# A change to a kernel

A Trainium2 kernel in Tile for eight cores. Each change is traced through the code before it is run; then its result is given, and at the end why.

## The inputs

From the reference program:

~~~python
D_MODEL = 1024
BATCH = 1
SEQ = 512
DEPTH = 1
HEAD_DIM = 64
NSA_HEADS = D_MODEL // 2 // HEAD_DIM
NSA_KV_GROUPS = 2
CMP_BLOCK = 32
CMP_STRIDE = 16
CMP_HIDDEN = 256
SEL_BLOCK = 64
SEL_TOPN = 16
NSA_WINDOW = 512
SWA_HEADS = D_MODEL // 2 // HEAD_DIM
SWA_KV_HEADS = 2
SWA_WINDOW = 128
REL_BUCKETS = 32
REL_MAX_DIST = 128
MEM_LEN = 256
XATTN_HEADS = 4
XATTN_HEAD_DIM = D_MODEL // XATTN_HEADS
D_FF = ((8 * D_MODEL // 3 + 127) // 128) * 128
NSA_WIDTH = NSA_HEADS * HEAD_DIM
NSA_KV_WIDTH = NSA_KV_GROUPS * HEAD_DIM
SWA_WIDTH = SWA_HEADS * HEAD_DIM
SWA_KV_WIDTH = SWA_KV_HEADS * HEAD_DIM
IN_WIDTH = NSA_WIDTH + 6 * NSA_KV_WIDTH + 3 * NSA_HEADS + SWA_WIDTH + 2 * SWA_KV_WIDTH + 2 * D_MODEL
Q_BLOCK = 128
EPS = 1e-6
NEG_INF = -1e30
FORCE = 1e4
kernel_name = 'hybrid_nsa_swa_sink_macaron_layer'
~~~

The reference program's inputs, by name, type and shape, before any split over the cores:

~~~text
x: bfloat16 [1, 512, 1024]
mem: bfloat16 [1, 256, 1024]
norm_ffn1: bfloat16 [1, 1024]
w1_gate: bfloat16 [1, 1024, 2816]
w1_up: bfloat16 [1, 1024, 2816]
w1_down: bfloat16 [1, 2816, 1024]
norm_mix: bfloat16 [1, 1024]
w_in: bfloat16 [1, 1024, 4120]
cmp_pe_k: bfloat16 [1, 32, 64]
cmp_w1_k: bfloat16 [1, 2048, 256]
cmp_w2_k: bfloat16 [1, 256, 64]
cmp_pe_v: bfloat16 [1, 32, 64]
cmp_w1_v: bfloat16 [1, 2048, 256]
cmp_w2_v: bfloat16 [1, 256, 64]
attn_sinks: bfloat16 [1, 8]
rel_bias: bfloat16 [32, 16]
w_up_a: bfloat16 [1, 512, 1024]
w_up_b: bfloat16 [1, 512, 1024]
w_out: bfloat16 [1, 1024, 1024]
norm_xattn: bfloat16 [1, 1024]
norm_mem: bfloat16 [1, 1024]
w_xq: bfloat16 [1, 1024, 1024]
w_xkv: bfloat16 [1, 1024, 2048]
w_xo: bfloat16 [1, 1024, 1024]
norm_ffn2: bfloat16 [1, 1024]
w2_gate: bfloat16 [1, 1024, 2816]
w2_up: bfloat16 [1, 1024, 2816]
w2_down: bfloat16 [1, 2816, 1024]
norm_final: bfloat16 [1024]
~~~

## The kernel

This version passes the check below. Parts that the changes do not touch are left out, as marked.

~~~python
import math
from contextlib import ExitStack
import numpy as np
import ml_dtypes
import concourse.bass as bass
from concourse import mybir
BF = mybir.dt.bfloat16
F32 = mybir.dt.float32
H = mybir.dt.float16
ACT = mybir.ActivationFunctionType
ALU = mybir.AluOpType
AX = mybir.AxisListType
GROUPS = [list(range(8))]
ALL = ("core_a", "core_b", "hbm")
D = 1024
EPS = 1e-6
NEG = -1e30
TABW = 1024
FS = 64.0
def input_shard_spec():
    return {
        "w1_gate": (None, None, ALL),
# ... lines 23 to 32 left out
def _bucket(d):
    d = np.maximum(d, 0)
    dm = np.maximum(d, 1).astype(np.float32)
    large = 16 + (np.log(dm / np.float32(16)) / np.float32(math.log(8.0)) * 16).astype(np.int32)
    large = np.minimum(large, 31)
    return np.where(d < 16, d, large)
def _tables():
    bf = ml_dtypes.bfloat16
# ... lines 41 to 60 left out
    cst = np.concatenate([np.eye(128), np.kron(np.eye(4), np.eye(32)[::-1]), rep.reshape(128, 256), sel.reshape(128, 24)], axis=1)
    return one.reshape(8, 33, 2 * TABW).astype(bf), cst.astype(bf), cv.astype(bf)
def kernel(tc, ins, outs):
    nc = tc.nc
    V, A, PE, G, SP = nc.vector, nc.scalar, nc.tensor, nc.gpsimd, nc.sync
# ... lines 66 to 69 left out
    W = {k: v[0] for k, v in ins.items() if len(v.shape) == 3}
# ... lines 71 to 74 left out
    with ExitStack() as es:
        es.enter_context(tc.manual_schedule())
        sb = es.enter_context(tc.sbuf_pool(name="sb", bufs=1))
        wk = es.enter_context(tc.sbuf_pool(name="wk", bufs=2))
        dr = es.enter_context(tc.tile_pool(name="dr", bufs=1, space=bass.MemoryType.DRAM))
        pp = es.enter_context(tc.psum_pool(name="pp", bufs=6))
        pt = es.enter_context(tc.psum_pool(name="pt", bufs=2))
        def S(name, shape, dt=BF, tag=None, bufs=1):
            return sb.tile(shape, dt, name=name, tag=tag or name, bufs=bufs)
        def PS(shape, dt=F32):
            return pp.tile(shape, dt, name="ps", tag="ps")
        def PT(shape, dt=BF):
            return pt.tile(shape, dt, name="pst", tag="pst")
        def preload(f):
            A.preload_act_table(f)
        def fmaj(k):
            return W[k].rearrange("(k p) n -> p k n", p=128)
        x = ins["x"][0]
        xa = [S(f"xa{a}", [128, 2, D], tag=f"xa{a}") for a in range(2)]
# ... lines 94 to 96 left out
        A.dma_start(out=rows1[:], in_=ins["norm_ffn1"][0].rearrange("(k p) -> k p", p=128))
        SP.dma_start(out=cst[:, 0:128], in_=cst_d[:, 0:128])
        ident, idrev, rep, sel = cst[:, 0:128], cst[:, 128:256], cst[0:64, 256:512], cst[:, 512:536]
        def ffn_w(i, tag):
            t = S(f"wf{i}", [128, 8704], tag=tag)
            return (t[:, 0:2816].rearrange("p (k n) -> p k n", k=8), t[:, 2816:5632].rearrange("p (k n) -> p k n", k=8),
                    t[:, 5632:8704].rearrange("p (k n) -> p k n", k=3))
        def gu_load(i, wg, wu, h, n=4, which=(0, 1)):
            for w in which:
                wt, k = ((wg, f"w{i}_gate"), (wu, f"w{i}_up"))[w]
                SP.dma_start(out=wt[:, n * h:n * h + n, :], in_=fmaj(k)[:, n * h:n * h + n, :])
        def down_load(i, wd):
            SP.dma_start(out=wd[:, 0:2, :], in_=W[f"w{i}_down"][0:256, :].rearrange("(k p) n -> p k n", p=128))
            SP.dma_start(out=wd[0:96, 2, :], in_=W[f"w{i}_down"][256:352, :])
# ... lines 111 to 132 left out
        with nc.allow_non_contiguous_dma(reason="tiny"):
            for h in range(4):
                G.dma_start(out=sink_bf[32 * h:32 * h + 32, :], in_=bass.AP(sk.tensor, h, [[0, 32], [4, 2]]))
        xo_own = S("xown", [32, 2, D])
        SP.dma_start(out=xo_own[:], in_=x.rearrange("(a i s) d -> s i a d", a=2, s=8)[bass.ds(pid, 1)].squeeze(0))
        onehot = S("onehot", [33, 2 * TABW], tag="wxq")
# ... lines 139 to 153 left out
        fence_d = dr.tile([1, 256], BF, name="fence_d")
        fence_h = dr.tile([1, 256], H, name="fence_h")
        fence_f = dr.tile([1, 256], F32, name="fence_f")
        nf = [0]
        def fence(ap):
            SP.dma_start(out={BF: fence_d, H: fence_h, F32: fence_f}[ap.dtype][0:1, 8 * nf[0]:8 * nf[0] + 8], in_=ap)
            nf[0] += 1
        ones = S("ones", [128, 128])
# ... lines 162 to 177 left out
        def warm(n):
            ps = PT([128, 512], F32)
            for _ in range(n):
                PE.matmul(ps[:, 0:384], wmt[:, 0:128], wmt[:], start=True, stop=True)
# ... lines 182 to 190 left out
        for _ in range(4):
            PE.matmul(psz[:], wz[:, 0:128], wz[:], start=True, stop=True)
        def gcol(n):
            return gF[:, {3: 0, 1: 8, 2: 16, 4: 24, 5: 32}[n]:][:, 0:8]
        def sumsq(tiles, ss, t0, which=(0, 1)):
            for t in which:
                xx = tiles[t]
                junk = S(f"jk{nf[0]}{t0}{t}", [128, D], tag=f"jk{t % 2}")
                if t % 2 == 0:
                    A.activation(junk[:], xx, ACT.Square, accum_out=ss[:, t0 + t:t0 + t + 1])
                else:
                    V.scalar_tensor_tensor(junk[:], xx, 1.0, xx, ALU.mult, ALU.mult, accum_out=ss[:, t0 + t:t0 + t + 1])
        def rdiag(ss, n, nt, t0=0):
            rt = S(f"rt{n}", [128, nt], F32)
            A.activation(rt[:], ss, ACT.Sqrt, bias=epst[:], scale=1.0 / D)
            rr = S(f"rr{n}", [128, nt], F32)
            V.reciprocal(rr[:], rt[:])
            dg = [wk.tile([128, 128], H, name=f"dg{t}", tag=f"dg{t}", bufs=1) for t in range(t0, t0 + nt)]
            for t in range(nt):
                V.tensor_scalar(dg[t][:], ident, rr[:, t:t + 1], None, ALU.mult)
            return dg
        gps1 = PT([128, 8])
        PE.transpose(gps1[:], rows1[:], ident[0:8, 0:8])
# ... lines 214 to 217 left out
        NV = 5
        def xpose(a):
            for t in range(2):
                pv, pa = PS([128, NV, 128], BF), (PT if a else PS)([128, 8 - NV, 128], BF)
                for ft in range(8):
                    PE.transpose((pv[:, ft, :] if ft < NV else pa[:, ft - NV, :]), xa[a][:, t, 128 * ft:128 * ft + 128], ident)
                hv = hT[a].rearrange("p k (r t q) -> p t k q r", r=4, t=2)[:, t]
                for lo, hi in ([(0, 2), (2, NV)] if a == 0 and t == 1 else [(0, NV)]):
                    V.tensor_tensor(hv[:, lo:hi], pv[:, lo:hi].rearrange("p k (q r) -> p k q r", r=4),
                                    g1F[:, lo:hi].unsqueeze(2).unsqueeze(3).to_broadcast([128, hi - lo, 32, 4]), ALU.mult)
                for ft in range(NV, 8):
                    A.activation(hv[:, ft], pa[:, ft - NV, :].rearrange("p (q r) -> p q r", r=4), ACT.Copy, scale=g1F[:, ft:ft + 1])
        sizes = [128, 128, 96]
        act = [None, None]
        def gate_up(wg, wu, mov, ms, hooks=()):
            pg = {m: PS([128, 2, 256]) for m in ms}
            for k in range(8):
                if k >= 2 and k - 2 < len(hooks):
                    hooks[k - 2]()
                for m in ms:
                    for j, wt in enumerate((wg, wu)):
                        PE.matmul(pg[m][:sizes[m], j, :], wt[:, k, 128 * m:128 * m + sizes[m]], mov(k),
                                  start=(k == 0 and j == 0), stop=(k == 7), skip_group_check=True)
            return pg
        def silu(a, pg, ms, rb=None):
            zts, sgs = {}, {}
            for m in ms:
                z = sizes[m]
                sgs[m] = wk.tile([128, 256], H, name="sg", tag="sg", bufs=3)
                gate = pg[m][:z, 0, :]
                if rb is not None:
                    zts[m] = wk.tile([128, 2, 256], H, name="zt", tag="zt", bufs=3)
                    V.tensor_tensor(zts[m][:z].rearrange("p j (r i) -> p j r i", r=8), pg[m][:z].rearrange("p j (r i) -> p j r i", r=8),
                                    rb[:z].unsqueeze(1).to_broadcast([z, 2, 8, 32]), ALU.mult)
                    gate = zts[m][:z, 0, :]
                A.activation(sgs[m][:z], gate, ACT.Silu)
            for m in ms:
                z = sizes[m]
                up = pg[m][:z, 1, :] if rb is None else zts[m][:z, 1, :]
                V.scalar_tensor_tensor(act[a][:z, m, :], up, 0.5 / FS, sgs[m][:z], ALU.mult, ALU.mult)
        def down_mm(a, wd, fts):
            pss = [PS([128, 2, 256]) for _ in range(len(fts) // 2)]
            for ks in ((0, 1), (2,)):
                for n, ft in enumerate(fts):
                    for kk in ks:
                        PE.matmul(pss[n // 2][:, n % 2, :], wd[:sizes[kk], kk, 128 * ft:128 * ft + 128], act[a][:sizes[kk], kk, :],
                                  start=(kk == 0 and n % 2 == 0), stop=(kk == 2), skip_group_check=True)
            return pss
        def down_out(part, pss, nft=4):
            for n, ps in enumerate(pss):
                w = min(2, nft - 2 * n)
                dst = part[:, :, 2 * n:2 * n + w, :].rearrange("p s f i -> p f s i")
                src = ps[:, 0:w].rearrange("p f (s i) -> p f s i", s=8)
                if n % 2 == 0:
                    A.copy(dst, src)
                else:
                    V.tensor_copy(dst, src)
        def down_all(wd, split):
            tiles = [[PS([128, 2, 256]) for _ in range((n + 1) // 2)] for n in split]
            where = [(p, n) for p in range(2) for n in range(split[p])]
            for ks in ((0, 1), (2,)):
                for ft, (p, n) in enumerate(where):
                    for kk in ks:
                        PE.matmul(tiles[p][n // 2][:, n % 2, :], wd[:sizes[kk], kk, 128 * ft:128 * ft + 128], act[1][:sizes[kk], kk, :],
                                  start=(kk == 0 and n % 2 == 0), stop=(kk == 2), skip_group_check=True)
            return tiles
        def a2a(cc, recv, part, n):
            return cc.remote_dma_broadcast_einops(recv, part[:].rearrange("p s f i -> p s (f i)"),
                                                  remote_sem=cc.sems[n], rearrange="R p S f -> S p R f")
        def new_act(i):
            for a in range(2):
                act[a] = S(f"act{i}{a}", [128, 3, 256], H, tag=f"act{a}")
            last = i == 2 and [S("part2_10", [128, 8, 5, 32], H, tag="hT"), S("part2_11", [128, 8, 3, 32], H, tag="part11")]
            return [[S(f"part{i}_{a}{p}", [128, 8, 4, 32], H, tag=f"part{a}{p}") for p in range(2)] if i == 1 or a == 0 else last
                    for a in range(2)]
        def rsum(recv, first=None, res=None, cutf=4):
# ... lines 294 to 304 left out
            for p in range(2):
                for q in range(8):
                    PE.matmul(out[p][:].rearrange("p f i -> p (f i)"), id32[:], recv[p][:, q, :],
                              start=False, stop=(q == 7), skip_group_check=True)
            return out
        tab = S("tab", [8, 2, TABW], tag="wxo")
        tabd = dr.tile([8, 2, TABW], BF, name="tabd")
        NK = [256, 512]
# ... lines 313 to 316 left out
        def mid_consts():
            gps = PT([128, 44])
            PE.transpose(gps[:], rows[:], ident[0:44, 0:44])
            V.tensor_copy(gT[:], gps[:])
            G.tensor_copy(gF[:, 0:8], gT[:, 0:8])
            G.tensor_scalar(gF[:, 8:16], gT[:, 8:16], 1.0 / 16, None, ALU.mult)
            G.tensor_scalar(gF[:, 16:24], gT[:, 16:24], 1.0 / 32, None, ALU.mult)
            G.tensor_scalar(gF[:, 24:32], gT[:, 24:32], 1.0 / 16, None, ALU.mult)
            G.tensor_scalar(gF[:, 32:40], gT[:, 32:40], 1.0 / 64, None, ALU.mult)
            G.tensor_copy(kcS[:, :, :, 62], gT[:, 40:44].rearrange("p (j m) -> p j m", j=2))
            G.memset(kcS[:, :, :, 63], 0.0)
        def mid_tab(w, hh):
            ps = PT([8, 512], F32)
            PE.matmul(ps[:], relp[:, 8 * w:8 * w + 8],
                      onehot[:, w * TABW + 512 * hh:w * TABW + 512 * hh + 512], start=True, stop=True)
            A.copy(tab[:, w, 512 * hh:512 * hh + 512], ps[:])
# ... lines 333 to 335 left out
        G.tensor_copy(idh[:], ident)
        G.tensor_scalar(id32[:], ident, FS, None, ALU.mult)
        xpose(0)
        part = new_act(1)
        rrb = S("rrb", [128, 2, 256], F32, tag="kmg")
        def stats(a, which=(0, 1)):
            sumsq([xa[a][:, t, :] for t in range(2)], ss0, 2 * a, which)
        def spread(a):
            psr = PT([128, 2, 128], F32)
            for t in range(2):
                PE.matmul(psr[:, t, :], onesh[:], dgs[2 * a + t][:], start=True, stop=True, skip_group_check=True)
            (A.copy if a else V.tensor_copy)(rrb[:, a, :].rearrange("p (r t q) -> p t q r", r=4, t=2), psr[:].rearrange("p t (q r) -> p t q r", r=4))
        def second():
            stats(1, (0,))
            xpose(1)
            stats(1, (1,))
            dgs.extend(rdiag(ss0[:, 2:4], 1, 2, 2))
            preload(ACT.Silu)
# ... lines 354 to 363 left out
        va = [S(f"va{a}", [128, 3, 2, 128], H) for a in range(2)]
        h2 = S("h2", [128, 2, 8, 32], H, tag="hh", bufs=2)
        x1h = S("x1h", [128, 8, 64], H)
        kmg = S("kmg", [128, 8, 128], H)
# ... lines 368 to 374 left out
        if True:
# ... lines 376 to 378 left out
            AI = {(0, 0): 0, (1, 0): 1, (0, 1): 10, (1, 1): 11}
            def down(a, wd, part, p):
                pss = down_mm(a, wd, [4 * p + f for f in range(4)])
                down_out(part[a][p], pss)
                n = AI[a, p]
                inc[n] = a2a(cc, rv[a][p][:], part[a][p], n)
            def get(a):
                for p in range(2):
                    cc.wait_inc(cc.sems[AI[a, p]], inc[AI[a, p]], acquire=[rv[a][p][:]])
# ... lines 388 to 406 left out
            def kvraw(a):
                ps = rsum(rv[a], xo_own[:, a, :])
                sq = wk.tile([128, 8, 32], BF, name="sq", tag="sq", bufs=1)
                for p in range(2):
                    sl = slice(4 * p, 4 * p + 4)
                    V.tensor_tensor(hr[a][p][:], ps[p][:], gcol(1)[:, sl].unsqueeze(2).to_broadcast([128, 4, 32]), ALU.mult)
                    A.activation(sq[:, sl, :], ps[p][:], ACT.Square)
                return ps, sq
            kowns = []
            def kproj(a, sq, nxt=None):
                psk = PS([128, 5, 32])
                for k0 in (0, 4):
                    for j, (wt, c0) in enumerate(cols):
                        for k in range(k0, k0 + 4):
                            PE.matmul(psk[:, j, :], wt[:, k, c0:c0 + 128], hr[a][k // 4][:, k % 4, :], start=(k == 0 and j == 0), stop=(k == 7),
                                      skip_group_check=True)
                    if k0 == 0:
                        psn = PT([128, 32], F32)
                        for k in range(8):
                            PE.matmul(psn[:], ones[:], sq[:, k, :], start=(k == 0), stop=(k == 7))
                rt = wk.tile([128, 32], F32, name="frt", tag="frt")
                A.activation(rt[:], psn[:], ACT.Sqrt, bias=epss[:, 0:1], scale=1.0 / (256 * D))
                if nxt is not None:
                    preload(nxt)
                rr = wk.tile([128, 32], F32, name="frr", tag="frr")
                V.reciprocal(rr[:], rt[:])
                kown = wk.tile([128, 160], H, name="kown", tag="kown")
                V.tensor_tensor(kown[:].rearrange("p (j i) -> p j i", j=5), psk[:], rr[:].unsqueeze(1).to_broadcast([128, 5, 32]), ALU.mult)
                kowns.append(kown)
                inc[2 + 2 * a] = cc.remote_dma_broadcast_einops(ka[:, a], kown[:], remote_sem=cc.sems[2 + 2 * a], repeat="R p f -> S p R f")
                for p in range(2):
                    V.tensor_tensor(h2[:, a, 4 * p:4 * p + 4, :], hr[a][p][:], rr[:].unsqueeze(1).to_broadcast([128, 4, 32]), ALU.mult)
            def vproj(a):
                psv = PS([96, 128])
                for k in range(8):
                    for j, (wt, c0) in enumerate([(wAB, 896), (wAB, 1152), (wC, 664)]):
                        PE.matmul(psv[32 * j:32 * j + 32, :], h2[:, a, k, :], wt[:, k, c0:c0 + 128], start=(k == 0), stop=(k == 7),
                                  skip_group_check=True)
                vown = wk.tile([96, 128], H, name="vown", tag="vown")
                A.copy(vown[:], psv[:])
                inc[3 + 2 * a] = cc.remote_dma_broadcast_einops(va[a][:].rearrange("p t b c -> p (t b) c"), vown[:],
                                                                remote_sem=cc.sems[3 + 2 * a],
                                                                repeat="R (x i) c -> S (i R) x c", sizes={"i": 16, "x": 6})
            def keep(a, ps):
                for p in range(2):
                    A.activation(x1h[:, 4 * p:4 * p + 4, 32 * a:32 * a + 32], ps[p][:], ACT.Copy, scale=2.0)
# ... lines 453 to 470 left out
            def mem_t(fts):
                for ft in fts:
                    ps = PS([128, 256])
                    for t in range(2):
                        PE.matmul(ps[:, 128 * t:128 * t + 128], memt[t][:, 128 * ft:128 * ft + 128], dg3[t][:], start=True, stop=True)
                    if ft % 2:
                        A.activation(wmf[1][:, aoff[ft // 2]], ps[:], ACT.Copy, scale=gcol(3)[:, ft:ft + 1])
                    else:
                        V.tensor_scalar(wmf[0][:, voff[ft // 2]], ps[:], gcol(3)[:, ft:ft + 1], None, ALU.mult)
            kvo = S("kvo", [128, 512], H)
            def mem_k():
                ps = PS([128, 256])
                for k in range(8):
                    PE.matmul(ps[:], wm[k % 2][:, 0, k // 2, 0:128], wm[k % 2][:, 1, k // 2, :], start=(k == 0), stop=(k == 7))
                A.copy(kvo[:, 0:256], ps[:])
            def mem_v(ps, t):
                for k in range(4 * t, 4 * t + 4):
                    PE.matmul(ps[:], wm[k % 2][:, 0, k // 2, 128:256], wm[k % 2][:, 1, k // 2, :], start=(k == 0), stop=(k == 7))
# ... lines 489 to 511 left out
        def qproj(q, wt, c0):
            psq = PS([128, 4, 64])
            for m in range(4):
                for g in range(2):
                    for k in range(8):
                        PE.matmul(psq[64 * g:64 * g + 64, m, :], wt[:, k, c0 + 256 * g + 64 * m:c0 + 256 * g + 64 * m + 64], h2[:, :, k, :],
                                  start=(k == 0), stop=(k == 7))
            V.tensor_scalar(q[:], psq[:].rearrange("p m (a i) -> p a m i", a=2), 0.125, None, ALU.mult)
        fence(kowns[1][0:1, 0:8])
        gates16 = gall.rearrange("p r (j n) -> p (r j) n", j=2)
        KM = [(0, 0), (1, 0), (0, 1), (1, 1)]
        MK = [(0, 0), (0, 1), (1, 0), (1, 1)]
        def lin(wt, kk, src, order=KM, res=None, done=None, mid=None):
# ... lines 525 to 529 left out
            for n, (p, kh) in enumerate(order):
# ... lines 531 to 534 left out
                for f in range(4):
                    for k in range(4 * kh, 4 * kh + 4):
                        PE.matmul(out[p][:, f, :], wt[:, k, 512 * p + 128 * f:512 * p + 128 * f + 128], src[:, k, :],
                                  start=(res is None and k == 0 and f == 0), stop=(k == kk - 1), skip_group_check=True)
                if done is not None and 4 * kh + 4 == kk:
                    done(p, out[p])
            return out
        oTa = S("oTa", [128, 4, 64], H)
        oTb = S("oTb", [128, 4, 64], H)
        kcT = S("kcT", [128, 31], H)
        vc = S("vc", [31, 2, 64], H)
        NMT = S("nmt", [128, 4, 4], F32)
        DEN = S("dent", [128, 4, 4], F32)
        SCT = S("sct", [128, 4, 4], F32)
        def kview(g, j, k0, k1):
            for h in range(2):
                i0, i1 = max(k0 // 8, 32 * h) - 32 * h, min(k1 // 8, 32 * h + 32) - 32 * h
                if i0 < i1:
                    yield 256 * h + 8 * i0 - k0, 8 * (i1 - i0), ka[64 * g:64 * g + 64, h, :, 32 * j + i0:32 * j + i1].rearrange("p r i -> p i r")
        def stage1(u):
# ... lines 555 to 563 left out
            nm = NMT[:, hg, br:br + 1]
            V.tensor_reduce(nm, ps[:, :n], AX.X, ALU.max, negate=True)
            if br == 3:
                V.tensor_tensor(nm, nm, nsink[:, g:g + 1], ALU.min)
            P = wk.tile([128, 512], H, name="P", tag="P", bufs=3)
            A.activation(P[:, :n], ps[:, :n], ACT.Exp, bias=nm, accum_out=DEN[:, hg, br:br + 1])
            return P, n
        def stage2(u, P, n):
            nb = (n + 127) // 128
            w = min(n, 128)
            tp = PT([128, 4, 128], H)
            for b in range(nb):
                PE.transpose(tp[:w, b, :], P[:, 128 * b:128 * b + w], idh[:])
            pT = wk.tile([128, 4, 128], H, name="pT", tag="pT", bufs=3)
            if u[0] == 3 and u[1] == 0:
                A.copy(pT[:w, :nb, :], tp[:w, :nb, :])
            else:
                V.tensor_copy(pT[:w, :nb, :], tp[:w, :nb, :])
            return pT, nb
        def stage3(u, pT, nb, oo):
            br, half, g = u
            for b in range(nb):
                if br == 0:
                    n = 15 if half == 0 else 31
                    PE.matmul(oo, pT[:n, b, :], vc[:n, g, :], start=True, stop=True, skip_group_check=True)
                else:
                    kb = KB0[half] // 128 if br == 3 else 0
                    PE.matmul(oo, pT[:, b, :], va[(kb + b) // 2][:, br - 1, (kb + b) % 2, 64 * g:64 * g + 64], start=(b == 0), stop=(b == nb - 1),
                              skip_group_check=True)
        def finish(o16, half, g, oT, start=True):
            for par in range(2):
                PE.matmul(oT[64 * par:64 * par + 64, 2 * g:2 * g + 2, 32 * half:32 * half + 32], o16[:],
                          idh[:].rearrange("p (a b i) -> p b a i", a=2, b=2)[:, par], start=start, stop=True, skip_group_check=True)
        oo = [PS([128, 6, 64]) for _ in range(2)]
        P_ = {}
        def s1(u):
            P_[u] = stage1(u)
        def tr(u):
            P_[u] = stage2(u, *P_[u])
        def ov(u):
            stage3(u, *P_[u], seg(u[1], u[0], u[2]))
        def seg(half, br, g):
            return oo[1 - half if br == 3 else half][:, 2 * br - 2 + g, :]
        o16s = [wk.tile([128, 64], H, name="o16", tag="o16", bufs=4) for _ in range(4)]
        es_o = [wk.tile([128, 2], F32, name="es_o", tag="es_o", bufs=2) for _ in range(2)]
        def swa(half):
            hs = slice(2 * half, 2 * half + 2)
            es_in = wk.tile([128, 2], F32, name="es_in", tag="es_in")
            V.tensor_tensor(es_in[:], NMT[:, hs, 3], sinkf[:], ALU.add)
            A.activation(es_o[half][:], es_in[:], ACT.Exp)
        def swa_out(half):
            hs = slice(2 * half, 2 * half + 2)
            V.tensor_tensor(SCT[:, hs, 3], DEN[:, hs, 3], es_o[half][:], ALU.add)
            V.reciprocal(SCT[:, hs, 3], SCT[:, hs, 3])
            for g in range(2):
                V.tensor_scalar(o16s[2 * half + g][:], seg(half, 3, g), SCT[:, 2 * half + g, 3:4], None, ALU.mult)
        qproj(qb, wC, 24)
        psg = PS([64, 24])
        for a in range(2):
            for k in range(8):
                PE.matmul(psg[32 * a:32 * a + 32], h2[:, a, k, :], wC[:, k, 0:24], start=(k == 0), stop=(k == 7))
        V.tensor_copy(kmg[:].rearrange("p r (j i) -> p r j i", j=2)[:, :, :, 32:64], ka[:, 1, :, 0:64].rearrange("p r (j i) -> p r j i", j=2))
        s1((3, 0, 0))
        for j in range(2):
            for g in range(2):
                for p in range(2):
                    G.tensor_copy(kcS[64 * p:64 * p + 64, j, :, 31 * g:31 * g + 31],
                                  kmg[64 * g:64 * g + 64, bass.ds((pidg % 2) * 4 + p, 2, 2), bass.ds(pidg // 2 + 64 * j, 31, 2)])
        s1((3, 0, 1))
        qproj(qa, wAB, 0)
        tr((3, 0, 0))
        gth = S("gth", [64, 24], H)
        A.activation(gth[:], psg[:], ACT.Tanh, scale=0.5)
        tr((3, 0, 1))
        s1((1, 0, 0))
        ov((3, 0, 0))
        s1((1, 0, 1))
        ov((3, 0, 1))
        cpart = S("cpart", [128, 4, 64], H)
        gsh = S("gsh", [128, 8, 128], H, tag="part0")
        mkv = S("mkv", [128, 8, 512], H, tag="hT")
        gt = PS([128, 2, 24])
        for half in range(2):
            PE.matmul(gt[:, half, :], rep[:, 128 * half:128 * half + 128], gth[:], start=True, stop=True)
        s1((2, 0, 0))
        tr((1, 0, 0))
        psp = PS([128, 4, 64])
        for j in range(2):
            for ht in range(2):
                for m in range(2):
                    PE.matmul(psp[:, 2 * j + ht, :], cw1[:, j, m, 128 * ht:128 * ht + 128], kcS[:, j, m, :], start=(m == 0), stop=(m == 1))
        V.tensor_copy(cpart[:], psp[:])
        inc[8] = cc.remote_dma_broadcast_einops(cR, cpart[:].rearrange("p a (b n) -> p (a b) n", b=2), remote_sem=cc.sems[8],
                                                rearrange="R p S f -> S p R f")
        late = []
        wup = S("wup", [128, 2, 4, D], tag="r1")
        wout = S("wout", [128, 8, D], tag="w1")
        wxq = S("wxq", [128, 8, D])
        wxo = S("wxo", [128, 8, D])
        rowsl = [(wup[:, j], k, i) for j, k in ((1, "w_up_b"), (0, "w_up_a")) for i in range(4)]
        rowsl += [(wt, k, i) for wt, k in ((wout, "w_out"), (wxq, "w_xq"), (wxo, "w_xo")) for i in range(8)]
        for n in range(1, 32, 3):
            grp = rowsl[n if n > 1 else 0:n + 3]
            while grp:
                wt, k, i = grp[0]
                c = sum(1 for e in grp if e[1] == k)
                SP.dma_start(out=wt[:, i:i + c, :], in_=fmaj(k)[:, i:i + c, :])
                grp = grp[c:]
            late.append(wt[0:1, i:i + 1, 0:8])
            if n < 31:
                fence(late[-2] if n > 1 else cpart[0:1, 0, 0:8])
        w2g, w2u, w2d = ffn_w(2, "w2")
        gu_load(2, w2g, w2u, 0, 2)
        gu_load(2, w2g, w2u, 1, 2, (0,))
        gsel = S("gsel", [128, 2, 24], F32)
        for half in range(2):
            V.scalar_tensor_tensor(gsel[:, half, :], gt[:, half, :], 1.0, sel, ALU.add, ALU.mult)
        graw = S("graw", [128, 2, 6], F32)
        V.tensor_reduce(graw[:], gsel[:].rearrange("p a (b h) -> p a b h", h=4), AX.X, ALU.add)
        s1((2, 0, 1))
        tr((1, 0, 1))
        ov((1, 0, 0))
        gates = S("gates", [128, 2, 3, 2], F32)
        V.tensor_scalar(gates[:], graw[:].rearrange("p a (b g) -> p a b g", g=2), 0.5, None, ALU.mult)
        for half in range(2):
            V.tensor_scalar(gates[:, half, 0, :], gates[:, half, 0, :], cval[:, half:half + 1], None, ALU.mult)
        s1((3, 1, 0))
        tr((2, 0, 0))
        ov((1, 0, 1))
        swa(0)
        swa_out(0)
        for a in range(2):
            cc.wait_inc(cc.sems[6 + a], inc[6 + a], acquire=[hB[:, a]])
        psx = {}
        def gate_part(j, h):
            if h == 0:
                psx[j] = PS([128, 2, 8, 32])
            for k in range(4 * h, 4 * h + 4):
                PE.matmul(psx[j][:], wGs[:, k, 128 * j:128 * j + 128], hB[:, :, :, 32 * k:32 * k + 32], start=(k == 0), stop=(k == 7))
            if h == 1:
                A.activation(gsh[:, :, 64 * j:64 * j + 64].rearrange("p r (a i) -> p a r i", a=2), psx[j][:], ACT.Tanh, scale=0.5)
        gate_part(0, 0)
        s1((3, 1, 1))
        tr((2, 0, 1))
        ov((2, 0, 0))
        cc.wait_inc(cc.sems[8], inc[8], acquire=[cR])
        psm = PT([128, 32], F32)
        for q in range(8):
            PE.matmul(psm[:], idh[:], cR[:, q, :], start=(q == 0), stop=(q == 7))
        cown = S("cown", [128, 32], H)
        V.tensor_copy(cown[:], psm[:])
        inc[12] = cc.remote_dma_broadcast_einops(cG, cown[:], remote_sem=cc.sems[12], repeat="R p f -> S p R f")
        gate_part(0, 1)
        s1((1, 1, 0))
        tr((3, 1, 0))
        ov((2, 0, 1))
        cc.wait_inc(cc.sems[12], inc[12], acquire=[cG])
        s1((1, 1, 1))
        tr((3, 1, 1))
        ov((3, 1, 0))
        swa(1)
        pbias = S("pbias", [128, 4], F32)
        V.tensor_copy(pbias[:], csum[:, :, 62])
        hx = S("hx", [128, 4, 62], F32, tag="jk0")
        V.tensor_tensor(hx[:], csum[:, :, 0:62], pbias[:].unsqueeze(2).to_broadcast([128, 4, 62]), ALU.add)
        hu = S("hu", [128, 4, 62], F32, tag="jk1")
        s1((2, 1, 0))
        V.scalar_tensor_tensor(hu[:], hx[:], 0.044715, hx[:], ALU.mult, ALU.mult)
        V.scalar_tensor_tensor(hu[:], hu[:], 1.0, hx[:], ALU.add, ALU.mult)
        tr((1, 1, 0))
        hth = S("hth", [128, 4, 62], F32, tag="xown")
        A.activation(hth[:], hu[:], ACT.Tanh, scale=math.sqrt(2.0 / math.pi))
        hid = S("hid", [128, 4, 2, 31], H)
        V.scalar_tensor_tensor(hid[:].rearrange("p a g n -> p (a g n)"), hth[:].rearrange("p a n -> p (a n)"), 1.0,
                               hx[:].rearrange("p a n -> p (a n)"), ALU.add, ALU.mult)
        s1((2, 1, 1))
        ov((3, 1, 1))
        gate_part(1, 0)
        tr((1, 1, 1))
        ov((1, 1, 0))
        gate_part(1, 1)
        psc = PS([128, 31])
        for g in range(2):
            for ht in range(2):
                PE.matmul(psc[64 * g:64 * g + 64, :], cw2[:, 0, ht, :], hid[:, ht, g, :], start=(ht == 0), stop=(ht == 1))
        A.activation(kcT[:], psc[:], ACT.Copy, scale=0.5)
        psw = PS([31, 2, 64])
        for g in range(2):
            for ht in range(2):
                PE.matmul(psw[:, g, :], hid[:, 2 + ht, g, :], cw2[:, 1, ht, :], start=(ht == 0), stop=(ht == 1))
        A.activation(vc[:], psw[:], ACT.Copy, scale=0.5)
        inc[9] = cc.remote_dma_broadcast_einops(gall, gsh[:], remote_sem=cc.sems[9], rearrange="R p S f -> S p R f")
        cc.wait_inc(cc.sems[9], inc[9], acquire=[gall])
        es_c.close()
        t1s = [wk.tile([128, 64], F32, name="t1", tag="t1", bufs=4) for _ in range(4)]
        t2s = [wk.tile([128, 64], H, name="t2", tag="t2", bufs=4) for _ in range(4)]
        order = [(h, g) for h in range(2) for g in range(2)]
        def comb_a(half):
            for g in range(2):
                A.activation(t1s[2 * half + g][:], seg(half, 1, g), ACT.Copy, scale=SCT[:, 2 * half + g, 1:2])
        def comb_v(half):
            for g in range(2):
                V.scalar_tensor_tensor(t2s[2 * half + g][:], seg(half, 2, g), SCT[:, 2 * half + g, 2:3], t1s[2 * half + g][:], ALU.mult, ALU.add)
        V.reciprocal(SCT[:, :, 1:3], DEN[:, :, 1:3])
        for half in range(2):
            hs = slice(2 * half, 2 * half + 2)
            V.tensor_tensor(SCT[:, hs, 1:3], SCT[:, hs, 1:3], gates[:, half, 1:3].rearrange("p b g -> p g b"), ALU.mult)
        swa_out(1)
        tr((2, 1, 0))
        psC = [PS([128, 2, 31]) for _ in range(2)]
        PC = wk.tile([128, 4, 32], H, name="PC", tag="PC", bufs=1)
        CN = [15, 31]
        for half in range(2):
            n = CN[half]
            b0 = 512 - NK[half] + 31
            for g in range(2):
                PE.matmul(psC[g][:, half, :n], idrev, bias[0][g][:, b0:b0 + 16 * (n - 1) + 1:16], start=True, stop=False, skip_group_check=True)
                PE.matmul(psC[g][:, half, :n], qa[64 * g:64 * g + 64, half].rearrange("p m i -> p (m i)"), kcT[64 * g:64 * g + 64, :n],
                          start=False, stop=True, skip_group_check=True)
        for half in range(2):
            n = CN[half]
            for g in range(2):
                V.tensor_reduce(NMT[:, 2 * half + g, 0:1], psC[g][:, half, :n], AX.X, ALU.max, negate=True)
        for half in range(2):
            n = CN[half]
            for g in range(2):
                hg = 2 * half + g
                A.activation(PC[:, hg, :n], psC[g][:, half, :n], ACT.Exp, bias=NMT[:, hg, 0:1], accum_out=DEN[:, hg, 0:1])
        tr((2, 1, 1))
        ov((1, 1, 1))
        oTBp = PS([128, 4, 64])
        for half in range(2):
            for g in range(2):
                finish(o16s[2 * half + g], half, g, oTBp)
        V.tensor_copy(oTb[:], oTBp[:])
        ov((2, 1, 0))
        ov((2, 1, 1))
        comb_a(0)
        comb_a(1)
        psv2 = PS([128, 256])
        mem_v(psv2, 0)
        V.reciprocal(SCT[:, :, 0], DEN[:, :, 0])
        V.tensor_tensor(SCT[:, :, 0].rearrange("p (a g) -> p a g", a=2), SCT[:, :, 0].rearrange("p (a g) -> p a g", a=2), gates[:, :, 0], ALU.mult)
        comb_v(0)
        tpC = PT([128, 4, 128], H)
        pTC = wk.tile([32, 4, 128], H, name="pTC", tag="pTC", bufs=1)
        for half in range(2):
            for g in range(2):
                PE.transpose(tpC[:CN[half], 2 * half + g, :], PC[:, 2 * half + g, :CN[half]], idh[:])
        V.tensor_copy(pTC[:15, 0:2, :], tpC[:15, 0:2, :])
        V.tensor_copy(pTC[:31, 2:4, :], tpC[:31, 2:4, :])
        comb_v(1)
        mem_v(psv2, 1)
        ooC = [PS([128, 2, 64]) for _ in range(2)]
        o16c = [wk.tile([128, 64], H, name="o16", tag="o16", bufs=4) for _ in range(4)]
        for g in range(2):
            for half in range(2):
                PE.matmul(ooC[g][:, half, :], pTC[:CN[half], 2 * half + g, :], vc[:CN[half], g, :], start=True, stop=True,
                          skip_group_check=True)
        for g in range(2):
            for half in range(2):
                hg = 2 * half + g
                if g:
                    V.tensor_scalar(o16c[hg][:], ooC[g][:, half, :], SCT[:, hg, 0:1], None, ALU.mult)
                else:
                    A.activation(o16c[hg][:], ooC[g][:, half, :], ACT.Copy, scale=SCT[:, hg, 0:1])
        A.copy(kvo[:, 256:512], psv2[:])
        preload(ACT.Sqrt)
        with tc.collective(replica_groups=GROUPS, shared_outs=[mkv[:]], sems=1) as cc:
            i2 = cc.remote_dma_broadcast_einops(mkv[:], kvo[:], remote_sem=cc.sems[0], repeat="R p f -> S p R f")
            cc.wait_inc(cc.sems[0], i2, acquire=[mkv[:]])
        mg = [S(f"mg{j}", [128, 8, 64], H) for j in range(2)]
        oTAp = []
        def last_o(p, ps):
            if p:
                return
            oTAp.append(PS([128, 4, 64]))
            for n, (h, g) in enumerate(order):
                finish(t2s[2 * h + g], h, g, oTAp[0], n == 0)
            for h, g in order:
                finish(o16c[2 * h + g], h, g, oTAp[0], False)
            V.tensor_copy(oTa[:], oTAp[0][:])
        psb = lin(wup[:, 1], 4, oTb, KM, None, last_o)
        for p in range(2):
            sl = slice(4 * p, 4 * p + 4)
            V.scalar_tensor_tensor(mg[1][:, sl, :], gates16[:, 8 + 4 * p:12 + 4 * p, :], 1.0, psb[p][:], ALU.add, ALU.mult)
        psa = lin(wup[:, 0], 4, oTa)
        mrg = S("mrg", [128, 8, 64], H)
        for p in range(2):
            sl = slice(4 * p, 4 * p + 4)
            V.scalar_tensor_tensor(mg[0][:, sl, :], gates16[:, sl, :], 1.0, psa[p][:], ALU.add, ALU.mult)
            V.tensor_tensor(mrg[:, sl, :], mg[0][:, sl, :], mg[1][:, sl, :], ALU.add)
        x2h = S("x2h", [128, 8, 64], H)
        x3h = S("x3h", [128, 8, 64], H)
        xg2 = S("xg2", [128, 8, 64], H, tag="hh", bufs=2)
        sq2 = wk.tile([128, 8, 64], BF, name="sq", tag="sq", bufs=1)
        def out2(p, ps):
            sl = slice(4 * p, 4 * p + 4)
            V.tensor_tensor(xg2[:, sl, :], ps[:], gcol(2)[:, sl].unsqueeze(2).to_broadcast([128, 4, 64]), ALU.mult)
            A.activation(sq2[:, sl, :], ps[:], ACT.Square, scale=0.5)
        ps2 = lin(wout, 8, mrg, MK, x1h, out2)
        xrt = S("xrt", [128, 2], F32)
        def stat2():
            psr = PT([128, 1], F32)
            for c in range(2):
                for k in range(8):
                    PE.matmul(psr[64 * c:64 * c + 64, :], sq2[:, k, :], ones[:, 0:1], start=(k == 0), stop=(k == 7))
            A.activation(xrt[:, 0:1], psr[:], ACT.Sqrt, bias=epst[:], scale=1.0 / D)
            preload(ACT.Exp)
            V.reciprocal(xrt[:, 1:2], xrt[:, 0:1])
# ... lines 874 to 876 left out
        def scores(p):
            pss.append(PS([128, 256]))
            for hd in (2 * p, 2 * p + 1):
                for k in range(2):
                    PE.matmul(pss[p][64 * (hd % 2):64 * (hd % 2) + 64, :], qx[p][:, 2 * (hd % 2) + k, :], mkv[:, hd, 256 * k:256 * k + 256],
                              start=(k == 0), stop=(k == 1))
# ... lines 883 to 885 left out
        def softmax(j):
            px.append(pxt[:, j, :])
            xm.append(S(f"xm{j}", [128, 1], F32))
            xd.append(S(f"xd{j}", [128, 2], F32))
            V.tensor_reduce(xm[j][:], pss[j][:], AX.X, ALU.max, negate=True)
            V.tensor_tensor(xm[j][:], xm[j][:], rr2, ALU.mult)
            A.activation(px[j], pss[j][:], ACT.Exp, bias=xm[j][:], scale=rr2, accum_out=xd[j][:, 0:1])
        def mid_q(n, out):
            if n == 3:
                V.tensor_copy(qx[0], out[0][:])
                stat2()
# ... lines 897 to 907 left out
        for j in range(2):
            V.reciprocal(xd[j][:, 1:2], xd[j][:, 0:1])
            V.tensor_scalar(px[j], px[j], xd[j][:, 1:2], None, ALU.mult)
        for j in range(2):
            tp = PT([128, 2, 128], H)
            for t in range(2):
                PE.transpose(tp[:, t, :], px[j][:, 128 * t:128 * t + 128], idh[:])
            V.tensor_copy(pxT[j], tp[:])
            if j == 0:
                warm(1)
        ox = S("ox", [128, 8, 64], H, tag="kvo")
        for j in range(2):
            pso = PS([128, 4, 64])
            for hd in (2 * j, 2 * j + 1):
                for dt in range(2):
                    for t in range(2):
                        PE.matmul(pso[:, 2 * (hd % 2) + dt, :], mkv[:, 4 + hd, 256 * t + 128 * dt:256 * t + 128 * dt + 128],
                                  pxT[j][:, t, 64 * (hd % 2):64 * (hd % 2) + 64], start=(t == 0), stop=(t == 1))
            if j == 0:
                A.copy(ox[:, 0:4, :], pso[:])
                fence(ox[0:1, 3, 0:8])
                gu_load(2, w2g, w2u, 1, 2, (1,))
            else:
                V.tensor_copy(ox[:, 4:8, :], pso[:])
        xg4 = [S(f"xg4{q}", [128, 2, 64], H) for q in range(4)]
        sq4 = wk.tile([128, 8, 64], BF, name="sq", tag="sq", bufs=1)
        hAt = S("hA", [128, 4, 8, 128], H, tag="wxq")
        hA = [hAt[:, q] for q in range(4)]
        rrA = S("rrA", [128, 8, 64], F32, tag="kmg")
        with tc.collective(replica_groups=GROUPS, shared_outs=[hAt[:], rrA[:]], sems=5) as cc:
            incs = []
            ps3 = []
            for q in range(4):
                ps = PS([128, 2, 64])
                PE.matmul(ps[:].rearrange("p f i -> p (f i)"), idh[:], x2h[:, 2 * q:2 * q + 2, :].rearrange("p f i -> p (f i)"),
                          start=True, stop=False, skip_group_check=True)
                ps3.append(ps)
            for q, ps in enumerate(ps3):
                sl = slice(2 * q, 2 * q + 2)
                for kh in range(2):
                    for f in range(2):
                        for k in range(4 * kh, 4 * kh + 4):
                            PE.matmul(ps[:, f, :], wxo[:, k, 256 * q + 128 * f:256 * q + 128 * f + 128], ox[:, k, :],
                                      start=False, stop=(k == 7), skip_group_check=True)
                V.tensor_tensor(xg4[q][:], ps[:], gcol(4)[:, sl].unsqueeze(2).to_broadcast([128, 2, 64]), ALU.mult)
                incs.append(cc.remote_dma_broadcast_einops(hA[q], xg4[q][:].rearrange("p f i -> p (f i)"),
                                                           remote_sem=cc.sems[q], repeat="R p f -> S p R f"))
                A.activation(sq4[:, sl, :], ps[:], ACT.Square)
                if q % 2 == 0:
                    fence(xg4[q][0:1, 1, 0:8])
                    gu_load(2, w2g, w2u, 2 + q // 2, 2)
            for q in range(4):
                V.tensor_copy(x3h[:, 2 * q:2 * q + 2, :], ps3[q][:])
            for q in range(4):
                cc.wait_inc(cc.sems[q], incs[q], acquire=[hA[q]])
            preload(ACT.Sqrt)
            mov2 = [lambda k, a=a: hA[k // 2][:, :, 64 * (k % 2) + 32 * a:64 * (k % 2) + 32 * a + 32] for a in range(2)]
            rr4 = S("rr4", [128, 64], F32)
            def stat4():
                psr = PT([128, 64], F32)
                for k in range(8):
                    PE.matmul(psr[:], ones[:], sq4[:, k, :], start=(k == 0), stop=(k == 7))
                rt4 = wk.tile([128, 64], F32, name="frt", tag="frt")
                A.activation(rt4[:], psr[:], ACT.Sqrt, bias=epss[:, 0:1], scale=1.0 / (256 * D))
                preload(ACT.Silu)
                V.reciprocal(rr4[:], rt4[:])
                incs.append(cc.remote_dma_broadcast_einops(rrA[:], rr4[:], remote_sem=cc.sems[4], repeat="R p f -> S p R f"))
            pg0 = gate_up(w2g, w2u, mov2[0], (0, 1, 2), [stat4])
            fence(rr4[0:1, 0:8])
            down_load(2, w2d)
            cc.wait_inc(cc.sems[4], incs[4], acquire=[rrA[:]])
        part = new_act(2)
        rv2 = [[S(f"recv20{p}", [128, 8, 128], H, tag=f"rv0{p}") for p in range(2)],
               [S("recv210", [128, 8, 160], H, tag="wxo"), S("recv211", [128, 8, 96], H, tag="rv11")]]
        cutf = [4, 5]
        y = S("y", [128, 2, 8, 32], H, tag="mg0")
        fs = [[slice(0, 128 * cutf[a]), slice(128 * cutf[a], D)] for a in range(2)]
        ytt = [S(f"yt{a}", [32, D], tag=f"jk{a}") for a in range(2)]
        yt = [[ytt[a][:, f] for f in fs[a]] for a in range(2)]
        yat = [S(f"ya{a}", [32, 8 * D], tag=("r1", "w1")[a]) for a in range(2)]
        yv = [[yat[a][:, 8 * f.start:8 * f.stop].rearrange("p (r f) -> p r f", r=8) for f in fs[a]] for a in range(2)]
        ov = outs[0][0].rearrange("(a i r) d -> a i r d", a=2, r=8)
        silu(0, pg0, (0, 1, 2), rrA[:, :, 0:32])
        pg = gate_up(w2g, w2u, mov2[1], (0,))
        silu(1, pg, (0,), rrA[:, :, 32:64])
        with tc.collective(replica_groups=GROUPS, shared_outs=[rv2[0][0][:], rv2[0][1][:], rv2[1][0][:], rv2[1][1][:], yat[0][:], yat[1][:]], sems=8) as cc:
            inc2 = {}
            def down2(a, p):
                down_out(part[a][p], down_mm(a, w2d, [4 * p + f for f in range(4)]))
                send2(a, p)
            def send2(a, p):
                n = (0, 1, 4, 5)[2 * a + p]
                inc2[a, p] = (n, a2a(cc, rv2[a][p][:], part[a][p], n))
            def get2(a):
                for p in range(2):
                    n, i = inc2[a, p]
                    cc.wait_inc(cc.sems[n], i, acquire=[rv2[a][p][:]])
            def tail1(a):
                c = cutf[a]
                ps = rsum(rv2[a], None, x3h[:, :, 32 * a:32 * a + 32], c)
                sq = wk.tile([128, 8, 32], BF, name="sq", tag="sq", bufs=1)
                for p, sl in enumerate((slice(0, c), slice(c, 8))):
                    A.activation(sq[:, sl, :], ps[p][:], ACT.Square)
                    V.tensor_tensor(y[:, a, sl, :], ps[p][:], gcol(5)[:, sl].unsqueeze(2).to_broadcast([128, sl.stop - sl.start, 32]), ALU.mult)
                return sq
            def tail2(a, sq):
                c = cutf[a]
                ps = PS([32, 1])
                yps = [PT([32, 128 * n], H) for n in (c, 8 - c)]
                for p, (lo, hi) in enumerate(((0, c), (c, 8))):
                    for k in range(lo, hi):
                        PE.matmul(ps[:], sq[:, k, :], ones[:, 0:1], start=(k == 0), stop=(k == 7))
                for p, (lo, hi) in enumerate(((0, c), (c, 8))):
                    for k in range(lo, hi):
                        PE.transpose(yps[p][:, 128 * (k - lo):128 * (k - lo) + 128], y[:, a, k, :], idh[:])
                rt = wk.tile([32, 2], F32, name="yrt", tag="yrt")
                A.activation(rt[:, 0:1], ps[:], ACT.Sqrt, bias=epss[0:32, 1:2], scale=1.0 / (4096 * D))
                V.reciprocal(rt[:, 1:2], rt[:, 0:1])
                V.tensor_scalar(yt[a][0], yps[0][:], rt[:, 1:2], None, ALU.mult)
                A.activation(yt[a][1], yps[1][:], ACT.Copy, scale=rt[:, 1:2])
            def gather(a):
                iy = []
                for p in range(2):
                    n = (2, 3, 6, 7)[2 * a + p]
                    iy.append((n, cc.remote_dma_broadcast_einops(yv[a][p], yt[a][p], remote_sem=cc.sems[n], repeat="R p f -> S p R f")))
                for p in range(2):
                    cc.wait_inc(cc.sems[iy[p][0]], iy[p][1], acquire=[yv[a][p]])
            def store(a):
                for p in range(2):
                    (SP, (SP, A)[a])[p].dma_start(out=ov[a, :, :, fs[a][p]], in_=yv[a][p])
            down2(0, 0)
            down2(0, 1)
            get2(0)
            for m in (1, 2):
                pg = gate_up(w2g, w2u, mov2[1], (m,))
                silu(1, pg, (m,), rrA[:, :, 32:64])
            preload(ACT.Sqrt)
            pd = down_all(w2d, (5, 3))
            for p in range(2):
                down_out(part[1][p], pd[p], (5, 3)[p])
                send2(1, p)
            sq0 = tail1(0)
            tail2(0, sq0)
            get2(1)
            gather(0)
            sq1 = tail1(1)
            tail2(1, sq1)
            gather(1)
        store(0)
        store(1)
~~~

## The check

Each version is built for the chip and then run in the instruction-level simulator with its race detector on. The run must end, and the outputs must be finite and agree with the reference within bounds. A version can fail by a data race, a semaphore race, a deadlock, NaN or inf, wrong values, a read of memory that it has not written, or a refusal by the build. The simulator fills memory that was never written with NaN and refuses most reads of bytes that still belong to an earlier tile. Tile gives a tile its slot at its first write; tiles of one tag take their slots in the order in which the code first writes them, while other ready work may be reordered; a deadlock over slots is found when the kernel is built. The race detector takes semaphore waits and drains, with what follows from them, as order. Queue order serves between TensorE's matmuls and transposes, except in the row-tile case below; on another engine it does not order a compute instruction's write after an earlier compute instruction's read, whatever the distance. It also counts as data races, when nothing orders them, two engines on one PSUM bank and 32-partition quadrant, reads included; two matmuls from different row tiles of one tiling mode into one bank and quadrant; and two Pool instructions in which different Q7 cores both read or both write the same 16 partitions, the cores being counted from each operand's start partition. A wait on an engine's compute instruction covers its earlier compute instructions. Most reads of SBUF or PSUM bytes last written under another tensor's name are refused, padding included.

## Change 1, to the kernel above

~~~diff
--- before.py
+++ after.py
@@ -695,12 +695,12 @@
         for a in range(2):
             cc.wait_inc(cc.sems[6 + a], inc[6 + a], acquire=[hB[:, a]])
         psx = {}
-        def gate_part(j, h):
+        def gate_part(j, h, ks=None):
             if h == 0:
                 psx[j] = PS([128, 2, 8, 32])
-            for k in range(4 * h, 4 * h + 4):
+            for k in ks or range(4 * h, 4 * h + 4):
                 PE.matmul(psx[j][:], wGs[:, k, 128 * j:128 * j + 128], hB[:, :, :, 32 * k:32 * k + 32], start=(k == 0), stop=(k == 7))
-            if h == 1:
+            if h == 1 and k == 7:
                 A.activation(gsh[:, :, 64 * j:64 * j + 64].rearrange("p r (a i) -> p a r i", a=2), psx[j][:], ACT.Tanh, scale=0.5)
         gate_part(0, 0)
         s1((3, 1, 1))
@@ -741,7 +741,7 @@
         gate_part(1, 0)
         tr((1, 1, 1))
         ov((1, 1, 0))
-        gate_part(1, 1)
+        gate_part(1, 1, (4, 5))
         psc = PS([128, 31])
         for g in range(2):
             for ht in range(2):
@@ -752,6 +752,7 @@
             for ht in range(2):
                 PE.matmul(psw[:, g, :], hid[:, 2 + ht, g, :], cw2[:, 1, ht, :], start=(ht == 0), stop=(ht == 1))
         A.activation(vc[:], psw[:], ACT.Copy, scale=0.5)
+        gate_part(1, 1, (6, 7))
         inc[9] = cc.remote_dma_broadcast_einops(gall, gsh[:], remote_sem=cc.sems[9], rearrange="R p S f -> S p R f")
         cc.wait_inc(cc.sems[9], inc[9], acquire=[gall])
         es_c.close()
@@ -1010,6 +1011,16 @@
                     A.activation(sq[:, sl, :], ps[p][:], ACT.Square)
                     V.tensor_tensor(y[:, a, sl, :], ps[p][:], gcol(5)[:, sl].unsqueeze(2).to_broadcast([128, sl.stop - sl.start, 32]), ALU.mult)
                 return sq
+            red = S("red", [128, 2, 128], F32, tag="xa1")
+            xf = S("xf", [128, 8, 32], F32, tag="xown")
+            def reduce0(p):
+                V.tensor_reduce(red[:, p], rv2[0][p][:].rearrange("p q f -> p f q"), AX.X, ALU.add)
+            def early0():
+                V.scalar_tensor_tensor(xf[:], red[:].rearrange("p a (f i) -> p (a f) i", i=32), FS, x3h[:, :, 0:32], ALU.mult, ALU.add)
+                sq = wk.tile([128, 8, 32], BF, name="sq", tag="sq", bufs=1)
+                A.activation(sq[:], xf[:], ACT.Square)
+                V.tensor_tensor(y[:, 0], xf[:], gcol(5).unsqueeze(2).to_broadcast([128, 8, 32]), ALU.mult)
+                return sq
             def tail2(a, sq):
                 c = cutf[a]
                 ps = PS([32, 1])
@@ -1039,14 +1050,15 @@
             down2(0, 1)
             get2(0)
             for m in (1, 2):
+                reduce0(m - 1)
                 pg = gate_up(w2g, w2u, mov2[1], (m,))
                 silu(1, pg, (m,), rrA[:, :, 32:64])
+            sq0 = early0()
             preload(ACT.Sqrt)
             pd = down_all(w2d, (5, 3))
             for p in range(2):
                 down_out(part[1][p], pd[p], (5, 3)[p])
                 send2(1, p)
-            sq0 = tail1(0)
             tail2(0, sq0)
             get2(1)
             gather(0)
~~~

### Trace

1. The hunks, in order.
 - `gate_part` gains `ks`, and its tanh now needs `h == 1 and k == 7`. It touches the `psx[j]` bank, `wGs`, `hB` and `gsh`.
 - `gate_part(1, 1)` becomes `(4, 5)`, placed before `psc`.
 - `gate_part(1, 1, (6, 7))` follows the copy into `vc` and precedes the `inc[9]` send. It touches the order of `psx[1]`, `psc` and `psw` in tag "ps" (6 slots).
 - New `red` (tag "xa1") and `xf` (tag "xown"), with the functions `reduce0` and `early0`. They touch `rv2[0][p]`, `x3h`, `sq` (wk, bufs=1) and `y[:, 0]`.
 - `reduce0(m - 1)` enters the loop over m = 1, 2, `early0()` comes after the loop, and `tail1(0)` is removed.

2. Does each call of `gate_part` still run every k, and the tanh once? For (0, 0), `ks` is None, k = 0..3, h = 0 and there is no tanh. For (0, 1), k = 4..7, k ends at 7 and the tanh runs. For (1, 0), k = 0..3. For (1, 1, (4, 5)), k ends at 5 and there is no tanh. For (1, 1, (6, 7)), the start flag is false, stop is true at k = 7, and the tanh writes `gsh[:, :, 64:128]`. All eight k occur once, in order. This closes.

3. Can the open group in `psx[1]` be damaged while `psc` and `psw` are written? `[128, 2, 8, 32]` in F32 is 512 values, a whole 2 KiB bank. The Trainium skill's PSUM page states that a starting matmul clears written-bits only in its own bank and quadrants. `psc` and `psw` are other live tiles of tag "ps", so they lie in other banks. The k = 6, 7 matmuls find the bits of `psx[1]` set and add.

4. Can the longer life of `psx[1]` lock the six slots? Live around `psc` are `oo[0]`, `oo[1]`, `psx[1]`, `psc` and then `psw`, which makes five. The score tiles of `s1((2, 1, 0))` and `s1((2, 1, 1))` end with their reduce and exp, and those depend on nothing in `psx[1]`. On TensorE the order is k = 4, 5, then `psc`, `psw`, then k = 6, 7. On ScalarE it is the copy to `kcT`, the copy to `vc`, then the tanh. `vc` needs only `psw`, which comes before k = 6 on TensorE. `psC` takes two slots after that, when `psc`, `psw` and `psx[1]` have readers already queued that wait for no later tile. No cycle appears.

5. Does the `gsh` send still follow the tanh? The tanh is traced inside `gate_part(1, 1, (6, 7))`, one line before `remote_dma_broadcast_einops(gall, gsh[:], ...)`, so Tile sees the write to `gsh` before the read. `es_c.close()` still comes after `wait_inc` on `sems[9]`. The last reads of `hB` and `wGs` also precede the close. This closes.

6. Who owns the bytes of `red` and `xf`? `xa1` holds 2 x 1024 bf16, 4096 bytes, against 1024 for `red`. "xown" holds 4096 bytes, against 1024 for `xf`. Visible earlier tenants are `xa[1]`, read by the transposes and the sums of squares, then `xo_own`, read in `kvraw`, and `hth`, read by the `hid` line. All those reads come far earlier and none waits for the FFN tail, so each slot is released by readers already traced. `red[:, 0]` and `red[:, 1]` are both written before `early0` reads `red[:]`, and `xf` is written whole before its two reads. No byte under an older name is read.

7. Is `rv2[0][p]` landed when VectorE reads it? `get2(0)` waits on `sems[0]` and `sems[1]` with `acquire=[rv2[0][p][:]]`, and stands before the loop. `reduce0(0)` is traced at m = 1, after both waits. The removed `rsum` read the same tiles later under the same acquire, and no wait went with it. Nobody sends into `rv2[0]` again. Ordered.

8. Are shapes and operands legal? The input viewed as "p f q" is `[128, 128, 8]` in fp16, reduced over q = 8, and the output is `[128, 128]` in F32, so no low-precision sum arises. `red` viewed as `(a f) i` has a stepping 128 and f stepping 32, so 4 x 32 = 128 merges into `[128, 8, 32]`. `x3h[:, :, 0:32]` is `[128, 8, 32]`. The operands are in SBUF, start at partition 0 and use the free dimension only; FS is an immediate. This closes.

9. Are the values the same? The old matmuls add `id32 @ recv[p][:, q]`, with `id32` = ident x FS, over eight q, into ft = 4p + f for cut 4. The new line gives FS x red + x3h at ft = 4a + f, i: the same map. The residual's scale inside `rsum` lies in lines left out. The printed scales agree with one: `act` carries 0.5 / FS, so FS x sum is half the FFN, and `x3h` is a plain copy of `ps3`. `gcol(5)` carries 1/64, and `tail2` divides the mean square by 4096, which matches an unscaled x. F32 in SBUF holds the same range as PSUM.

10. Does `y[:, 0]` or `sq` clash? `sq` has one slot. `sq4` was last read in `stat4`. `sq0` is written by the Square in `early0` and read by the matmuls of `tail2(0)`. The `sq` of `tail1(1)` follows those reads in the code. `y` takes "mg0" at the write in `early0`, long after `mg[0]` was added into `mrg`. `tail2(0)` transposes `y[:, 0]` after the VectorE write. Between them stand `down_all` and the sends, which use neither.

11. Does the earlier work disturb its neighbours? `reduce0` sits before the gate matmuls and depends on none of them; `silu(1, ...)` on VectorE follows it. `early0` needs no PSUM, so the five tiles of `down_all` (3 + 2) keep at least the slots they had. The `x3h` reads follow its four VectorE copies, with Tile's waits between. The Square runs before `preload(ACT.Sqrt)` on its own queue; the Trainium skill's ScalarE page says a load is placed before each activation that needs one.

12. Weighing: nothing found breaks. The riskiest new access is the VectorE reduce of `rv2[0][p]`, closed by `cc.wait_inc(cc.sems[n], i, acquire=[rv2[a][p][:]])` in `get2(0)`. What remains open is the residual scale in the unseen `rsum` lines and any unseen tenant of "xa1". The forecast is a pass.

Verdict before the run: it passes the check (chance of passing: 85 in 100).

### Result

The version passed the check.

## Why change 1 passed

A near version was refused by the build:

~~~text
ValueError: Not enough space for pool "wk" with 17.8125 kb per partition, max_allocated=0 in MemoryType.SB. There was 16 kb per partition left
Pool allocated at kernel.py:90
~~~

From that version to this one:

~~~diff
--- before.py
+++ after.py
@@ -1012,6 +1012,6 @@
                     V.tensor_tensor(y[:, a, sl, :], ps[p][:], gcol(5)[:, sl].unsqueeze(2).to_broadcast([128, sl.stop - sl.start, 32]), ALU.mult)
                 return sq
-            red = S("red", [128, 2, 128], F32)
-            xf = S("xf", [128, 8, 32], F32)
+            red = S("red", [128, 2, 128], F32, tag="xa1")
+            xf = S("xf", [128, 8, 32], F32, tag="xown")
             def reduce0(p):
                 V.tensor_reduce(red[:, p], rv2[0][p][:].rearrange("p q f -> p f q"), AX.X, ALU.add)
~~~

It passes. The change's weakest place is space. The near version gave `red` and `xf` no tag, so `S` used `tag or name` and each took a fresh slot. `red` is 2 x 128 x 4 = 1024 bytes per partition, `xf` 8 x 32 x 4 = 1024: 2 KiB in `sb`. The message has pool "wk" needing 17.8125 kb with 16 left, 1.8125 short. `tag="xa1"` and `tag="xown"` give the 2 KiB back: 18 kb left, 0.1875 kb (192 bytes) spare.

The rule: tiles of one tag share slots sized to the largest. `xa1` and `xown` already hold 2 x 1024 x 2 = 4096 bytes each, so neither grows. Their visible tenants `xa[1]`, `xo_own` and `hth` are read for the last time long before.

The early read is safe too. `get2(0)` names both `rv2[0][p]` in `acquire=`, so `reduce0` waits for the counts; the declaration itself executes nothing. A VectorE held there closes no ring across cores: every core's `down2(0, 0)` and `down2(0, 1)` stand earlier. `psx[1]` keeps its own bank until k = 7, then the tanh and the `gsh` send.

On a chip. No chip run of this version is shown, and a pass in the simulator leaves that open.

The trace in hindsight. The forecast was right. Steps 6 and 7 decided it: new tiles of 1024 bytes inside slots of 4096, and reads behind `acquire=`. No step's conclusion is found false, but step 7 words its mechanism wrongly: `get2(0)` does not itself wait, it only declares the counts, and it is the read of `rv2[0][p]` in `reduce0` that waits for them. Step 6 compared sizes but did not draw the conclusion that the near run makes the point: the shared tags add nothing to `sb`, where 2 KiB more leaves `wk` 1.8125 kb short. No step asked whether a VectorE held at `reduce0` could stop a peer; the earlier sends answer that. Step 9 rested on left-out `rsum` lines for the residual scale, and step 6 on the visible tenants of `xa1`; the pass settles both doubts for the simulator.

To carry over. When an added tile goes into a pool that is nearly full, check whether its tag is new or shared: a new tag adds its bytes times its `bufs`, while a shared one adds none if it fits the slot. Apart from space, check that the earlier tenants' last reads come before its first write.
